# A change to a kernel

A Trainium2 kernel in raw Bass. Each change is traced through the code before it is run; then its result is given, and at the end why.

## The inputs

From the reference program:

~~~python
D_MODEL = 1024
BATCH = 1
SEQ = 512
DEPTH = 1
S5_GROUPS = 16
S5_GROUP_DIM = 16
S5_WIDTH = S5_GROUPS * S5_GROUP_DIM
S5_STATE = 64
S5_DT_MIN = 1e-3
S5_DT_MAX = 1e-1
MLSTM_HEADS = 4
MLSTM_HEAD_DIM = 96
MLSTM_WIDTH = MLSTM_HEADS * MLSTM_HEAD_DIM
MLSTM_CHUNK = 128
CONV_WIDTH = 4
FOX_HEADS = 6
FOX_HEAD_DIM = 64
FOX_WIDTH = FOX_HEADS * FOX_HEAD_DIM
FOX_BLOCK = 128
N_BRANCHES = 3
FFN_HIDDEN = -(-8 * D_MODEL // (3 * 256)) * 256
EPS = 1e-6
IN_SIZES = (S5_WIDTH,
            MLSTM_WIDTH,
            MLSTM_WIDTH,
            MLSTM_WIDTH,
            MLSTM_HEADS,
            MLSTM_HEADS,
            FOX_WIDTH,
            FOX_WIDTH,
            FOX_WIDTH,
            FOX_HEADS,
            N_BRANCHES * D_MODEL)
N_IN = S5_WIDTH + 3 * MLSTM_WIDTH + 2 * MLSTM_HEADS + 3 * FOX_WIDTH + FOX_HEADS + N_BRANCHES * D_MODEL
kernel_name = 'hybrid_s5_mlstm_fox_adaln'
~~~

The reference program's inputs, by name, type and shape:

~~~text
x: float32 [1, 512, 1024]
c: float32 [1, 1024]
mod_w: float32 [1, 1024, 6144]
mod_b: float32 [1, 6144]
norm1_g: float32 [1, 1024]
norm2_g: float32 [1, 1024]
w_in: float32 [1, 1024, 5646]
b_in: float32 [1, 5646]
s5_a_re: float32 [1, 16, 64]
s5_a_im: float32 [1, 16, 64]
s5_log_dt: float32 [1, 16]
s5_b_re: float32 [1, 16, 64, 16]
s5_b_im: float32 [1, 16, 64, 16]
s5_c_re: float32 [1, 16, 16, 64]
s5_c_im: float32 [1, 16, 16, 64]
s5_d: float32 [1, 256]
s5_w_glu: float32 [1, 256, 256]
mlstm_conv_w: float32 [1, 4, 384]
mlstm_conv_b: float32 [1, 384]
mlstm_wq: float32 [1, 4, 96, 96]
mlstm_wk: float32 [1, 4, 96, 96]
mlstm_norm_g: float32 [1, 384]
w_up_s5: float32 [1, 256, 1024]
w_up_mlstm: float32 [1, 384, 1024]
w_up_fox: float32 [1, 384, 1024]
w_out: float32 [1, 1024, 1024]
ffn_w1: float32 [1, 1024, 2816]
ffn_w3: float32 [1, 1024, 2816]
ffn_w2: float32 [1, 2816, 1024]
final_g: float32 [1024]
~~~

## The kernel

This version passes the check below. Parts that the changes do not touch are left out, as marked.

~~~python
import math
from contextlib import ExitStack
import concourse.bass as bass
from concourse import mybir
F32 = mybir.dt.float32
F32R = mybir.dt.float32r
I32 = mybir.dt.int32
ALU = mybir.AluOpType
ACT = mybir.ActivationFunctionType
AX = mybir.AxisListType
P = 128
D = 1024
KB = D // P
L = 512
NT = L // P
# ... lines 16 to 19 left out
NS5 = S5W // GD * NST // P
MH, MD = 4, 96
MW = MH * MD
FH, FD = 6, 64
FW = FH * FD
NEG = -1.0e30
MAGIC = 1.5 * 2.0 ** 23
TWO_PI = 2.0 * math.pi
# ... lines 28 to 33 stand in the diff
OFF_FQ = OFF_MF + MH
OFF_FF = OFF_FQ + 3 * FW
# ... lines 36 to 41 left out
NA = len(A_CHUNKS)
COL0 = {"u": 0, "mqk": OFF_MQK, "mv": OFF_MQK + MW, "mo": OFF_MQK + 2 * MW,
        "fq": OFF_FQ, "fk": OFF_FQ + FW, "fv": OFF_FQ + 2 * FW, "g": OFF_G}
V_N1, V_N2, V_MOD, V_BIN, V_CW, V_CB, V_NG, V_D = 0, 8, 16, 64, 108, 120, 123, 126
VB = {"u": 0, "mqk": 2, "mv": 5, "mo": 8, "fq": 11, "fk": 14, "fv": 17, "g": 20}
S_UP = NA
S_OUT = S_UP + KB
S_F1 = S_OUT + KB
# ... lines 50 to 53 left out
PJ = [0, 512, 896, 1152]
def bcast(ap, n):
    return ap.unsqueeze(2).broadcast_to([ap.shape[0], ap.shape[1], n])
def build(nc, x, c, mod_w, mod_b, norm1_g, norm2_g, w_in, b_in, a_re, a_im, log_dt, b_re, b_im,
# ... lines 58 to 60 left out
    with es:
        base = (nc.sbuf_base + 127) // 128 * 128
        KiB = 1024
        def at(name, shape, dt, kib):
            return nc.alloc_sbuf_tensor_at(name, shape, dt, offset=base + int(kib * KiB))
        def sem(name):
            return es.enter_context(nc.semaphore(name))
        small = [0.0]
        def sm(name, cols, dt=F32, parts=P):
            t = at(name, [parts] + list(cols), dt, small[0])
            size = 4
            for n in cols:
                size *= n
            small[0] += (size + 31) // 32 * 32 / KiB
            return t
        ident = sm("ident", [P])
        negmask = sm("negmask", [P])
        ones = sm("ones", [P])
        vec = sm("vec", [P])
        s5c = sm("s5c", [P])
        modc = sm("modc", [48])
        gs1 = sm("gs1", [KB])
        gs2 = sm("gs2", [KB])
        cf = sm("cf", [KB])
        sp = sm("sp", [26, NS5])
        spi = sm("spi", [NS5], I32)
        th_hi_r = sm("th_hi_r", [NS5], F32R)
        fbias = sm("fbias", [1])
        bq8 = sm("bq8", [3])
        ngh = sm("ngh", [3])
        ssq = sm("ssq", [NT])
        rstd = sm("rstd", [NT])
# ... lines 93 to 98 stand in the diff
        gt = sm("gt", [NT, 36])
        emt = sm("emt", [NT, MH])
        mden = sm("mden", [2, NT])
        mrms = sm("mrms", [NT * MH])
# ... lines 103 to 106 left out
        h_hi = at("h_hi", [P, KB, L], F32R, 7)
        h_lo = at("h_lo", [P, KB, L], F32R, 23)
# ... lines 109 to 115 left out
        tab_c = at("tab_c", [P, NS5, L], F32, 67)
        tab_s = at("tab_s", [P, NS5, L], F32, 83)
# ... lines 118 to 120 left out
        xnT = at("xnT", [P, KB, L], F32, 99)
        hs = at("hs", [P, 2, L], F32, 121)
# ... lines 123 to 129 left out
        X = 131
# ... lines 131 to 134 left out
        tmpa = at("tmpa", [P, 2, L], F32, X + 6.5)
        ctmp = at("ctmp", [P, L], F32, X + 11.5)
        tpos = at("tpos", [P, L], F32, X + 11.5)
# ... lines 138 to 141 left out
        bpad = at("bpad", [P, 2176], F32, X + 21.5)
        pf = at("pf", [P, 2, L], F32, X + 21.5)
        pt = at("pt", [P, 2, L], F32, X + 25.5)
        Z = X + 29.5
# ... lines 146 to 154 left out
        modB = at("modB", [P, 2, KB, 512], F32, Z)
        fcum = at("fcum", [10, L], F32, Z + 36.125)
        rows1 = at("rows1", [P, P], F32, Z + 36.125)
        rows2 = at("rows2", [P, P], F32, Z + 36.625)
# ... lines 159 to 165 stand in the diff
        tmpp = at("tmpp", [P, L], F32, Z + 44.125)
        macc = at("macc", [P, 2, 256], F32, Z + 44.125)
        modrow = at("modrow", [1, 2, 512], F32, Z + 32.125)
        assert Z + 46.125 <= 207.5
# ... lines 170 to 177 left out
        XT = Z + 12.125
        xtok2 = at("xtok2", [P, NT, D], F32, XT)
        xT = at("xT", [P, KB, L], F32, XT + 16)
# ... lines 181 to 184 left out
        htmp = at("htmp", [P, 4, L], F32, 123)
        htm2 = at("htm2", [P, 4, L], F32, 131)
# ... lines 187 to 189 left out
        sil = at("sil", [P, 2, L], F32, 159)
        aa = at("aa", [P, 2, L], F32, 163)
# ... lines 192 to 197 stand in the diff
        assert 171 <= XT
        ps = [es.enter_context(nc.psum_tensor(f"bank{i}", [P, 512], F32)) for i in range(8)]
        s_const = sem("constants_ready")
# ... lines 201 to 213 left out
        dve_step = sem("dve_step")
# ... lines 215 to 218 left out
        s_modd = sem("mod_first_summed_dve")
# ... lines 220 to 225 left out
        s_modmm = sem("mod_piece_multiplied")
# ... lines 227 to 229 left out
        s_modc = sem("mod_columns_ready")
        s_ssq = sem("x_square_sums")
        s_std = sem("std_ready")
        s_xn = sem("x_normalised")
# ... lines 234 to 245 stand in the diff
        s_btc = sem("s5_b_copied")
# ... lines 247 to 260 left out
        s_rt = sem("token_rows_ready")
# ... lines 262 to 272 left out
        s_ms = sem("mlstm_scores")
# ... lines 274 to 284 left out
        s_nft = sem("fox_forget_rows")
# ... lines 286 to 298 left out
        s_x2t = sem("x_retransposed")
# ... lines 300 to 305 left out
        s_sq = sem("squares_ready")
# ... lines 307 to 315 stand in the diff
        s_alo = sem("act_lo_ready")
# ... lines 317 to 323 left out
        def win_cols(kind, i):
            c0 = COL0[kind] + P * i
# ... lines 326 to 342 left out
        assert S_F1 % 4 == 1 and S_F2 % 4 == 1
        (DT, MAG, EM1, ANG, TH, KQ, SN, SH, CM1, PP, QQ, DEN, CR, CI, T1, T2, THP, TLO, POL,
         T3) = range(20)
# ... lines 346 to 357 stand in the diff
            sp_.dma_start(rows2[96:104, :], row_view(c[0], 8)).then_inc(s_rows, 16)
# ... lines 359 to 361 left out
            for src, n, r in ROWS1[5:]:
                sp_.dma_start(rows1[r:r + n, :], src).then_inc(s_rows1, 16)
# ... lines 364 to 398 left out
            for e in range(2 * KB):
# ... lines 400 to 413 left out
                for d in range(12):
# ... lines 415 to 420 left out
                    if d >= 4:
# ... lines 422 to 428 stand in the diff
            with sp_.Fori(0, NF // 2) as i:
                for u in range(4):
                    s = S_F1 + u
# ... lines 432 to 451 left out
        def _(pool):
# ... lines 453 to 461 left out
            nc.gpsimd.iota(tpos[:], pattern=[[1, L]], base=0, channel_multiplier=0,
                           allow_small_or_imprecise_dtypes=True).then_inc(s_const, 1)
            nc.gpsimd.memset(wqk[:], 0.0).then_inc(s_pad, 1)
            T, TS = nc.gpsimd.tensor_tensor, nc.gpsimd.tensor_scalar
# ... lines 466 to 468 left out
            T(w0, w0, bcast(cf[:], 512), ALU.mult).then_inc(s_modp, 1)
# ... lines 470 to 496 stand in the diff
            for i in range(NS5):
                s_, c_ = tab_s[:, i], tab_c[:, i]
                pool.wait_ge(s_buc, i + 1)
                pool.wait_ge(s_tab, 2 * (i + 1))
# ... lines 501 to 507 left out
            for h in range(MH):
                for j in range(NT):
                    pool.wait_ge(s_mp, NT * h + j + 1)
                    dst = pm[:, PJ[j]:PJ[j] + P]
                    nc.gpsimd.affine_select(out=dst, in_=dst, compare_op=ALU.is_ge, fill=0.0, base=0,
                                            pattern=[[1, P]], channel_multiplier=-1).then_inc(s_mk, 1)
            for e in range(2, 18):
# ... lines 515 to 520 left out
                if 0 <= n < KB:
                    pool.wait_ge(s_up, 3 * (n + 1))
                    b = n % 2
                    T(mt[b][:, 0], mt[b][:, 0], mt[b][:, 1], ALU.add).then_inc(s_sum, 1)
                    pool.wait_ge(s_sum, 2 * n + 1)
                    T(mt[b][:, 0], mt[b][:, 0], mt[b][:, 2], ALU.add).then_inc(s_sum, 1)
                n = e - 11
                if n >= 1:
                    pool.wait_ge(s_sq, n + 1)
                    if n == 1:
                        T(sqa[:], sq[:, 0], sq[:, 1], ALU.add).then_inc(s_sqa, 1)
# ... lines 532 to 544 stand in the diff
                T(g2w[:, :, 0:n], g2w[:, :, 0:n], bcast(cf[:], n), ALU.mult).then_inc(s_g2, 1)
                for half in (4, 2, 1):
                    step2 += 1
                    pool.wait_ge(s_g2, step2)
                    dst = g2w[:, 0:half, 0:n] if half > 1 else g2a[:, c0:c0 + n]
# ... lines 550 to 552 left out
                    T(dst, a, b, ALU.add).then_inc(s_g2, 1)
# ... lines 554 to 564 left out
        def _(act):
            steps = [0]
            def link(ins):
                steps[0] += 1
                ins.then_inc(act_step, 1)
                act.wait_ge(act_step, steps[0])
# ... lines 571 to 581 left out
            A(rstd[:], ssq[:], ACT.Sqrt, bias=epst[:, 0:1], scale=1.0 / D).then_inc(s_std, 1)
            act.wait_ge(s_scal, 1)
# ... lines 584 to 596 stand in the diff
                    act.wait_ge(w_mm, s - 2)
                A(whi[:, s % 3], raw[:, s % 4], ACT.Copy).then_inc(w_hi, 1)
            def evac(s):
                kind, i = A_CHUNKS[s]
                src = ps[s % 2]
                act.wait_ge(w_mm, s + 1)
                if kind == "f":
                    act.wait_ge(s_small, 16 * 16)
                    A(fz[:], src[0:36, :], ACT.Identity, bias=fbias[0:36, 0:1]).then_inc(s_evac, 1)
# ... lines 606 to 608 left out
                if kind in ("u", "mqk", "fk"):
                    dst = {"u": y5, "mqk": mqk, "fk": kf}[kind]
# ... lines 611 to 619 left out
                elif kind == "fq":
                    act.wait_ge(s_pad, 4)
                    A(qpad[0:FD, 2 * i, :], src[0:FD, :], ACT.Identity, bias=bq8[0:FD, i:i + 1],
                      scale=FD ** -0.5)
# ... lines 624 to 650 left out
            def fox_exp(n):
# ... lines 652 to 655 left out
                ln = P * (t + 1)
                A(pf[:, n % 2, 0:ln], ps[3 + n % 2][:, 0:ln], ACT.Exp, bias=nmx[:, n % 2:n % 2 + 1],
                  accum_out=rsum[:, n:n + 1]).then_inc(s_fe, 1)
            def fox_hi(t):
                act.wait_ge(s_foc, t + 1)
                A(yf_hi[:, :, t * P:(t + 1) * P], fox[:, :, t * P:(t + 1) * P], ACT.Copy).then_inc(s_yhi, 1)
            def row_copy(n):
                act.wait_ge(s_mrow, n + 1)
                A(modrow[:, n], ps[4 + n][0:1, :], ACT.Copy).then_inc(s_mrowc, 1)
            for k in range(KB):
                act.wait_ge(s_xt, k + 1)
                A(xnT[:, k], ps[k % 4][:], ACT.Copy).then_inc(s_xnc, 1)
            table(0)
# ... lines 669 to 689 stand in the diff
                    A(lf[:], lf[:], ACT.Ln, bias=1.0).then_inc(s_ln, 1)
                if t - 3 in S5_AT:
                    i = S5_AT.index(t - 3)
# ... lines 693 to 695 left out
                    else:
                        act.wait_ge(s_hlo, KB)
# ... lines 698 to 773 left out
                n = t - S_OUT - 3
                if 0 <= n < KB:
                    act.wait_ge(s_col, n + 1)
# ... lines 777 to 787 stand in the diff
            for s in range(S_F1, S_F1 + 2):
# ... lines 789 to 800 stand in the diff
            def silu_pair(i, u):
                n = i * 2 + u
                act.wait_ge(w_mm, n * 2 + (S_F1 + 1))
                A(sil[:, u], ps[2 * u][:], ACT.Silu).then_inc(s_sil, 1)
                act.wait_ge(s_h2, n + (KB + 1))
                A(a_hi[:, bass.ds(n, 1), :].rearrange("p a b -> p (a b)"), aa[:, u], ACT.Copy).then_inc(s_ahi, 1)
# ... lines 807 to 848 left out
        def _(dve):
            V = nc.vector
            steps = [0]
            def link(ins):
                steps[0] += 1
                ins.then_inc(dve_step, 1)
                dve.wait_ge(dve_step, steps[0])
# ... lines 856 to 866 left out
            def c_(n):
                return sp[:, n]
            are, aim, ldt = s5c[:, 0:8], s5c[:, 32:40], s5c[:, 64:72]
            def tt(o, a, b, op):
                link(V.tensor_tensor(o, a, b, op))
            def ts(o, a, s1, s2, op0, op1=None):
                link(V.tensor_scalar(o, a, s1, s2, op0, op1) if op1 is not None
                     else V.tensor_scalar(o, a, s1, None, op0))
            def stt(o, a, s1, b, op0, op1):
                link(V.scalar_tensor_tensor(out=o, in0=a, scalar=s1, in1=b, op0=op0, op1=op1))
# ... lines 877 to 897 left out
            tt(c_(ANG), c_(DT), aim, ALU.mult)
            ts(c_(KQ), c_(ANG), 1.0 / TWO_PI, MAGIC, ALU.mult, ALU.add)
            ts(c_(KQ), c_(KQ), MAGIC, None, ALU.subtract)
            for part in (C1, C2, C3):
# ... lines 902 to 911 stand in the diff
                V.tensor_scalar(xtok[:, t], xtok[:, t], rstd[:, t:t + 1], None, ALU.mult).then_inc(s_xn, 1)
            dve.wait_ge(t_rows, 2)
            V.tensor_copy(vec[:], ps[5][:, 0:P]).then_inc(t_cols, 1)
            dve.wait_ge(t_cols, 2)
            fq0 = V_BIN + VB["fq"]
            V.tensor_scalar(bq8[:], vec[:, fq0:fq0 + 3], FD ** -0.5, None, ALU.mult).then_inc(s_halfb, 1)
            V.tensor_scalar(ngh[:], vec[:, V_NG:V_NG + 3], 0.5, None, ALU.mult).then_inc(s_halfb, 1)
            g0, o0 = V_BIN + VB["g"], V_BIN + VB["mo"]
            V.tensor_scalar(hb[:, 0:24], vec[:, g0:g0 + 24], 0.5, None, ALU.mult).then_inc(s_halfb, 1)
# ... lines 921 to 942 left out
            def spread(t, q, ut, half):
                b0 = (q * NS5 + 4 * ut) * P
# ... lines 945 to 947 left out
            for q in range(2):
                tt(b3[0], bsrc[:, q], cr, ALU.mult)
                tt(b3[1], bsrc[:, 1 - q], ci, ALU.mult)
                for ut in range(2):
                    for half in range(2):
                        rows = slice(64 * half, 64 * half + 64)
                        V.tensor_tensor(spread(bpad, q, ut, half), b3[0][rows, 4 * ut:4 * ut + 4],
# ... lines 955 to 975 stand in the diff
                dve.wait_ge(s_ct, 1)
# ... lines 977 to 989 stand in the diff
            ts(w2m[:, 0], w2m[:, 0], cf[:, 0:1], None, ALU.mult)
            for k in range(1, KB):
# ... lines 992 to 995 left out
                else:
# ... lines 997 to 1003 stand in the diff
                                ALU.subtract).then_inc(w_lo, 1)
            lo(0)
            lo(1)
            dve.wait_ge(s_mod1, 4)
            V.tensor_tensor(modc[:, 0:16], ps[7][:, 0:16], vec[:, V_MOD:V_MOD + 16], ALU.add).then_inc(s_modc, 1)
            dve.wait_ge(s_modc, 1)
            V.scalar_tensor_tensor(out=gs1[:], in0=modc[:, 8:16], scalar=1.0, in1=vec[:, V_N1:V_N1 + 8],
                                   op0=ALU.add, op1=ALU.mult).then_inc(s_modc, 1)
# ... lines 1012 to 1021 stand in the diff
                if i >= 2:
                    dve.wait_ge(s_ymm, i - 1)
                pr, pi = pa[:, i % 2, 0], pa[:, i % 2, 1]
                link(V.tensor_tensor(pr, tab_c[:, i], bu[:, 0], ALU.mult))
# ... lines 1026 to 1042 left out
            def forget_rows():
# ... lines 1044 to 1047 left out
                link(V.tensor_tensor_scan(fcum[:], ones[0:10, 0:1].broadcast_to([10, L]), lf[:], 0.0,
                                          ALU.mult, ALU.add))
                link(V.tensor_copy(rt[0:MH, :], fz[32:36, :]))
                link(V.tensor_tensor(rt[0:MH, :], rt[0:MH, :], fcum[0:MH, :], ALU.subtract))
# ... lines 1052 to 1058 stand in the diff
                    return vec[:, V_CW + 3 * tap + i:V_CW + 3 * tap + i + 1]
                link(V.tensor_scalar(cx[:, i], mqk[:, i], wc(3), vec[:, V_CB + i:V_CB + i + 1],
# ... lines 1061 to 1077 left out
            def m_weight(h):
                for j in range(NT):
                    dve.wait_ge(s_ms, NT * h + j + 1)
                    dve.wait_ge(s_me, NT * h + j + 1)
                    b, c0 = m_bank[j]
# ... lines 1083 to 1109 left out
                                       op0=ALU.add, op1=ALU.mult).then_inc(s_hm, 1)
            def nft_row(t):
# ... lines 1112 to 1119 stand in the diff
                dve.wait_ge(s_fs, n + 1)
                if n >= 2:
# ... lines 1122 to 1125 left out
            def fox_out(t):
                dve.wait_ge(s_fe, FH * (t + 1))
                link(V.reciprocal(rinv[:, FH * t:FH * t + FH], rsum[:, FH * t:FH * t + FH]))
# ... lines 1129 to 1134 stand in the diff
            def fox_out_copy(t):
                dve.wait_ge(s_fot, t + 1)
                V.tensor_copy(fox[:, :, t * P:(t + 1) * P],
                              ps[5][:, 0:FW].rearrange("p (i n) -> p i n", n=P)).then_inc(s_foc, 1)
            def fox_lo(t):
                dve.wait_ge(s_yhi, 5 + t + 1)
                sl = slice(t * P, (t + 1) * P)
                V.tensor_tensor(yf_lo[:, :, sl], fox[:, :, sl], yf_hi[:, :, sl].bitcast(F32),
                                ALU.subtract).then_inc(s_ylo, 1)
            def merge_lo(n):
                dve.wait_ge(s_mhi, n + 1)
                V.scalar_tensor_tensor(out=m_lo[:, n], in0=mt[n % 2][:, 0], scalar=0.5,
                                       in1=m_hi[:, n].bitcast(F32), op0=ALU.mult,
                                       op1=ALU.subtract).then_inc(s_mlo, 1)
            def residual(n, bank, g0):
# ... lines 1150 to 1161 stand in the diff
                    dve.wait_ge(s_rtt, 1)
                    V.tensor_copy(gt[:].rearrange("p t n -> p (t n)"), ps[6][:, 0:NT * 36]).then_inc(s_gt, 1)
# ... lines 1164 to 1174 left out
                if t in (14, 22):
                    ut = (t - 14) // 8
# ... lines 1177 to 1195 left out
                if t == 38:
                    for i in range(2):
                        dve.wait_ge(s_yhi, i + 1)
                        V.scalar_tensor_tensor(out=ys_lo[:, i], in0=y5[:, i], scalar=0.5,
                                               in1=ys_hi[:, i].bitcast(F32), op0=ALU.mult,
                                               op1=ALU.subtract).then_inc(s_ylo, 1)
# ... lines 1202 to 1206 left out
                if t == 42:
                    for i in range(3):
                        dve.wait_ge(s_yhi, 2 + i + 1)
# ... lines 1210 to 1217 stand in the diff
                    fox_max(2 * p + 1)
                if t in (39, 42, 45):
# ... lines 1220 to 1241 left out
                        merge_lo(n)
                if t == S_OUT + 3:
# ... lines 1244 to 1249 stand in the diff
                        dve.wait_ge(s_modc, 3)
                        dve.wait_ge(s_x2c, KB)
                    dve.wait_ge(w_mm, S_OUT + n + 1)
                    residual(n, n % 2, 16)
                for d in range(12):
                    if MOD_AT[d] == t - S_UP - 2:
                        dve.wait_ge(s_mhalf, d + 1)
                        if d >= 2:
                            dve.wait_ge(s_modmm, d - 1)
                        V.tensor_reduce(macc[:, d % 2], modr[MOD_SLOT[d]][:, 0:4].rearrange("p k n -> p n k"),
                                        AX.X, ALU.add).then_inc(s_mred, 1)
            for n in range(S_F1 - 3 - S_OUT, KB):
# ... lines 1262 to 1287 stand in the diff
                dve.wait_ge(s_sil, n + 1)
                dve.wait_ge(w_mm, n * 2 + (S_F1 + 2))
                V.tensor_tensor(aa[:, u], sil[:, u], ps[2 * u + 1][:], ALU.mult).then_inc(s_h2, 1)
                dve.wait_ge(s_h2, n + (KB + 1))
                dve.wait_ge(s_ahi, n + 1)
                V.tensor_tensor(dst(a_lo), aa[:, u], dst(a_hi).bitcast(F32), ALU.subtract).then_inc(s_alo, 1)
# ... lines 1294 to 1336 left out
        def _(pe):
# ... lines 1338 to 1366 left out
            def mod_columns(j, rows):
                for i in range(4):
                    ins = mm(ps[7][:, 4 * j + i:4 * j + i + 1], rows[:, i * P:(i + 1) * P],
                             ones[0:rows.shape[0], 0:1], start=True, stop=True)
                ins.then_inc(s_mod1, 1)
# ... lines 1372 to 1382 stand in the diff
                b_transposes(g)
            pe.wait_ge(s_modp, 4)
# ... lines 1385 to 1399 stand in the diff
            def s5_bu(i):
                if i == 0:
                    pe.wait_ge(s_btc, 4)
                    pe.wait_ge(s_evac, A_CHUNKS.index(("u", 1)) + 1)
# ... lines 1404 to 1406 left out
                mm(ps[4][:], bT[:, 1, i, :], y5[:, i // 4], start=True, stop=True).then_inc(s_bu, 1)
            def s5_y(i):
# ... lines 1409 to 1414 left out
                for q in range(2):
                    b0 = (q * NS5 + i) * P
# ... lines 1417 to 1442 left out
            def m_scores(h):
                if h:
                    pe.wait_ge(s_md, NT * h)
                else:
# ... lines 1447 to 1453 stand in the diff
                for j in range(NT):
                    b, c0 = {0: (3, 0), 1: (4, 0), 3: (4, 384), 2: (7, 0)}[j]
                    mm(ps[b][:, c0:c0 + L - P * j], kr[:, h % 2, j * P:(j + 1) * P], qr[:, h % 2, j * P:L],
                       start=True, stop=True).then_inc(s_ms, 1)
            def m_numerators(h):
# ... lines 1459 to 1462 left out
                for t in range(NT):
                    for j in range(t + 1):
                        c0 = PJ[j] + P * (t - j)
# ... lines 1466 to 1486 left out
            def fox_scores(n):
                t, h = divmod(n, FH)
                ln = P * (t + 1)
                pe.wait_ge(s_nft, t + 1)
                if n >= 2:
                    pe.wait_ge(s_fe, n - 1)
                else:
# ... lines 1494 to 1500 stand in the diff
            def fox_transposes(n, outs):
# ... lines 1502 to 1505 left out
                else:
                    pe.wait_ge(s_mh, MH)
# ... lines 1508 to 1578 left out
            for s in range(NA):
# ... lines 1580 to 1585 stand in the diff
                    ins = split_mm(ps[s % 2][:], whi[:, s % 3, k], wlo[:, s % 4, k], h_hi[:, k], h_lo[:, k],
# ... lines 1587 to 1591 left out
            def late_mod(e):
                for d in range(12):
                    if MOD_AT[d] == e:
# ... lines 1595 to 1601 stand in the diff
                s = S_UP + n
# ... lines 1603 to 1654 left out
            mm(ps[2][:], ones[:], dg[:].rearrange("p t n -> p (t n)"), start=True, stop=True).then_inc(s_rb, 1)
            with pe.Fori(0, NF // 2) as i:
                for u in range(2):
                    for w in range(2):
                        s = S_F1 + 2 * u + w
                        pe.wait_ge(w_lo, i * 4 + (s + 1))
                        if w == 0:
# ... lines 1662 to 1668 stand in the diff
            pe.wait_ge(s_g2, 12)
            for m in range(KB):
                ins = mm(ps[7][:, 16 + m:17 + m], g2a[:, m * P:(m + 1) * P], ones[:, 0:1], start=True, stop=True)
# ... lines 1672 to 1686 left out
            for g in range(2 * NT):
                half, t = divmod(g, NT)
# ... lines 1689 to 1720 left out
~~~

## The check

Each version is built for the chip and then run in the instruction-level simulator with its race detector on. The run must end, and the outputs must be finite and agree with the reference within bounds. A version can fail by a data race, a semaphore race, a deadlock, NaN or inf, wrong values, a read of memory that it has not written, or a refusal by the build. The simulator fills memory that was never written with NaN and refuses most reads of bytes that still belong to an earlier tile. The race detector takes semaphore waits and drains, with what follows from them, as order. Queue order serves between TensorE's matmuls and transposes, except in the row-tile case below; on another engine it does not order a compute instruction's write after an earlier compute instruction's read, whatever the distance. It also counts as data races, when nothing orders them, two engines on one PSUM bank and 32-partition quadrant, reads included; two matmuls from different row tiles of one tiling mode into one bank and quadrant; and two Pool instructions in which different Q7 cores both read or both write the same 16 partitions, the cores being counted from each operand's start partition. A wait on an engine's compute instruction covers its earlier compute instructions. Most reads of SBUF or PSUM bytes last written under another tensor's name are refused, padding included.

## Change 1, to the kernel above

~~~diff
--- before.py
+++ after.py
@@ -28,6 +28,7 @@
 C1 = 6.28125
 C2 = 0.0019352436065673828
 C3 = TWO_PI - C1 - C2
+TURN = 6.2831850
 OFF_MQK = S5W
 OFF_MI = S5W + 3 * MW
 OFF_MF = OFF_MI + MH
@@ -93,6 +94,7 @@
         epst = sm("epst", [1])
         halfpi = sm("halfpi", [1])
         warm = sm("warm", [1])
+        sel = sm("sel", [10], F32R)
         warm2 = sm("warm2", [1])
         ldt2 = sm("ldt2", [2])
         hb = sm("hb", [27])
@@ -159,7 +161,8 @@
         negm = at("negm", [MH, L], F32, Z + 38.125)
         bsrc = at("bsrc", [P, 2, NS5, GD], F32, Z + 38.125)
         bbar = at("bbar", [P, 2, NS5 * GD], F32, Z + 39.125)
-        nft = at("nft", [10, 2, L], F32, Z + 40.125)
+        nft = at("nft", [42, 2, L], F32R, Z + 40.125)
+        negr = at("negr", [36, L], F32R, Z + 42.125)
         tmpc = at("tmpc", [P, L], F32, Z + 40.125)
         cdup = at("cdup", [P, 2, 2, 2, NST], F32, Z + 42.125)
         fo = at("fo", [P, FW], F32, Z + 44.125)
@@ -192,6 +195,7 @@
         sq2 = at("sq2", [P, 2, L], F32, 159)
         sqa2 = at("sqa2", [P, L], F32, 163)
         gfin = at("gfin", [P, D], F32, 167)
+        x1g = at("x1g", [P, KB, L], F32, XT)
         g2w = at("g2w", [P, KB, 384], F32, XT + 4)
         g2a = at("g2a", [P, D], F32, XT)
         otok = at("otok", [P, NT, D], F32, 71)
@@ -234,12 +238,12 @@
         s_xt = sem("x_transposed")
         s_xnc = sem("x_transposed_copied")
         s_hhi = sem("h_hi_ready")
+        s_hs = sem("h_in_float32")
         s_hlo = sem("h_lo_ready")
         s_evac = sem("w_in_chunk_out")
         s_scal = sem("s5_scalar_inputs")
         s_trig = sem("s5_trig")
         s_ang = sem("s5_angles")
-        s_angp = sem("s5_angle_steps_pool")
         s_tab = sem("s5_tables")
         s_bpad = sem("s5_b_placed")
         s_bt = sem("s5_b_transposed")
@@ -307,9 +311,12 @@
         s_sqa = sem("squares_accumulated")
         s_sqmm = sem("squares_summed")
         s_dg = sem("rstd_diagonal")
+        s_gs2 = sem("scale2_ready")
+        s_x1g = sem("x1_scaled")
         s_rb = sem("rstd_broadcast")
         s_h2 = sem("x1_and_act_products")
-        s_hf = sem("h2_in_float32")
+        s_hf = sem("h2_hi_ready")
+        s_hlop = sem("h2_lo_ready_pool")
         s_halfb = sem("scaled_biases_ready")
         s_sil = sem("silu_ready")
         s_ahi = sem("act_hi_ready")
@@ -346,12 +353,12 @@
         S5_AT = [3 + 2 * i for i in range(NS5)]
         MQK_AT = [18 + 3 * h for h in range(MH)]
         FOX_AT = 31
-        TAB0 = 4
         MOD_AT = (3, 4, 5, 7, 8, 9, 10, 11, 11, 12, 12, 13)
         MOD_SLOT = (0, 1, 2, 3, 4, 5, 2, 6, 7, 8, 3, 4)
-        MOD_BASE = 2 * KB * P
+        MOD_COL = (2048, 2304, 2560, 2816, 4096, 4352, 4608, 4864, 3072, 3328, 3584, 3840)
+        H2_POOL = (2, 5)
+        BT_BANK = (2, 3, 6, 1)
         FBANK = (0, 1, 2, 3, 7, 4, 5, 0)
-        ANG_STEPS = 9
         @block.sync
         def _(sp_):
             sp_.wait_ge(s_zero, 1)
@@ -422,7 +429,7 @@
                         sp_.wait_ge(s_mprod, d - 3)
                     if MOD_SLOT[d] in MOD_SLOT[:d]:
                         sp_.wait_ge(s_mred, MOD_SLOT[:d].index(MOD_SLOT[d]) + 1)
-                    c0 = MOD_BASE + 256 * d
+                    c0 = MOD_COL[d]
                     sp_.dma_start(modr[MOD_SLOT[d]][:], mod_w[:, c0:c0 + 256].rearrange("(k p) n -> p k n", p=P)
                                   ).then_inc(m_loaded[d % 4], 16)
             sp_.dma_start(gfin[:], final_g.rearrange("(a n) -> a n", a=1).broadcast_to([P, D])).then_inc(s_gf, 16)
@@ -470,27 +477,6 @@
             for n, half in enumerate((4, 2, 1)):
                 pool.wait_ge(s_modp, n + 1)
                 T(w0[:, 0:half], w0[:, 0:half], w0[:, half:2 * half], ALU.add).then_inc(s_modp, 1)
-            pool.wait_ge(s_scal, 3)
-            step = 0
-            def then_wait(ins, last=False):
-                nonlocal step
-                step += 1
-                ins.then_inc(s_angp, 1)
-                if not last:
-                    pool.wait_ge(s_angp, step)
-            for i in range(TAB0, NS5):
-                ta, r, u = tab_s[:, i], tab_c[:, i], tmpp[:]
-                then_wait(TS(ta, tpos[:], sp[:, THP, i:i + 1], MAGIC, ALU.mult, ALU.add))
-                TS(r, ta, MAGIC, -C1, ALU.subtract, ALU.mult).then_inc(s_angp, 1)
-                step += 1
-                then_wait(TS(u, tpos[:], th_hi_r[:, i:i + 1].bitcast(F32), None, ALU.mult))
-                then_wait(T(r, r, u, ALU.add))
-                then_wait(TS(u, ta, MAGIC, -(C2 + C3), ALU.subtract, ALU.mult))
-                then_wait(T(r, r, u, ALU.add))
-                then_wait(TS(u, tpos[:], sp[:, TLO, i:i + 1], None, ALU.mult))
-                then_wait(T(r, r, u, ALU.add))
-                then_wait(TS(r, r, -3.1415925, 3.1415925, ALU.max, ALU.min), True)
-            assert step == ANG_STEPS * (NS5 - TAB0)
             pool.wait_ge(s_mod1, 4)
             nc.gpsimd.memset(vm[:, :, :, MD], 1.0).then_inc(s_pad, 1)
             nc.gpsimd.memset(qpad[:], 0.0).then_inc(s_pad, 1)
@@ -532,13 +518,13 @@
                     else:
                         pool.wait_ge(s_sqa, n - 1)
                         T(sqa[:], sqa[:], sq[:, n % 2], ALU.add).then_inc(s_sqa, 1)
-            for k in range(KB):
+            for k in H2_POOL:
                 pool.wait_ge(s_hf, k + 1)
-                T(h_lo[:, k], htm2[:, k % 4], h_hi[:, k].bitcast(F32), ALU.subtract).then_inc(s_hlo, 1)
+                T(h_lo[:, k], htm2[:, k % 4], h_hi[:, k].bitcast(F32), ALU.subtract).then_inc(s_hlop, 1)
             step2 = 0
             for blk, c0 in enumerate(range(0, D, 384)):
                 n = min(384, D - c0)
-                pool.wait_ge(s_x2t, KB)
+                pool.wait_ge(s_h2, KB)
                 pool.dma_start(g2w[:, :, 0:n], mod_w[:, 5 * D + c0:5 * D + c0 + n].rearrange("(k p) n -> p k n", p=P)
                                ).then_inc(s_g2l, 16)
                 pool.wait_ge(s_g2l, 16 * (blk + 1))
@@ -584,13 +570,10 @@
             A(sp[:, SN], sp[:, TH], ACT.Sin).then_inc(s_trig, 1)
             A(sp[:, SH], sp[:, TH], ACT.Sin, scale=0.5).then_inc(s_trig, 1)
             def table(i):
-                if i < TAB0:
-                    act.wait_ge(s_ang, i + 1)
-                else:
-                    act.wait_ge(s_angp, ANG_STEPS * (i - TAB0 + 1))
-                A(tab_s[:, i], tab_c[:, i], ACT.Sin).then_inc(s_tab, 1)
+                act.wait_ge(s_ang, i + 1)
+                A(tab_s[:, i], tab_c[:, i], ACT.Sin, scale=TURN).then_inc(s_tab, 1)
                 link(A(tab_c[:, i], tab_c[:, i], ACT.Abs))
-                A(tab_c[:, i], tab_c[:, i], ACT.Sin, bias=halfpi[:, 0:1], scale=-1.0).then_inc(s_tab, 1)
+                A(tab_c[:, i], tab_c[:, i], ACT.Sin, bias=halfpi[:, 0:1], scale=-TURN).then_inc(s_tab, 1)
             def hi(s):
                 act.wait_ge(w_loaded[s % 4], SLOT_LOADS[s])
                 if s >= 3:
@@ -669,21 +652,25 @@
             row_copy(0)
             hi(0)
             hi(1)
-            table(1)
             row_copy(1)
             act.wait_ge(s_modc, 2)
             for k in range(KB):
-                A(h_hi[:, k], xnT[:, k], ACT.Identity, bias=modc[:, k:k + 1],
-                  scale=gs1[:, k:k + 1]).then_inc(s_hhi, 1)
+                b, g = modc[:, k:k + 1], gs1[:, k:k + 1]
+                if k % 2:
+                    if k >= 3:
+                        act.wait_ge(s_hlo, k - 1)
+                    A(hs[:, 1], xnT[:, k], ACT.Identity, bias=b, scale=g).then_inc(s_hs, 1)
+                A(h_hi[:, k], xnT[:, k], ACT.Identity, bias=b, scale=g).then_inc(s_hhi, 1)
+            hi(2)
             for t in range(1, S_F1):
-                if t >= 2:
+                if t >= 3:
                     hi(t)
                 if 3 <= t < NA + 3:
                     evac(t - 3)
                 if 11 <= t < 17:
                     v_copy(t - 11)
-                if t + 1 < NS5:
-                    table(t + 1)
+                if t < NS5:
+                    table(t)
                 if t == 4:
                     link(A(lf[:], fz[0:10, :], ACT.Abs))
                     link(A(lf[:], lf[:], ACT.Exp, scale=-1.0))
@@ -777,11 +764,18 @@
                     if n >= 2:
                         act.wait_ge(s_sqa, max(1, n - 2))
                     A(sq[:, n % 2], xT[:, n], ACT.Square).then_inc(s_sq, 1)
+            def scaled(n):
+                A(x1g[:, n], xT[:, n], ACT.Copy, scale=gs2[:, n:n + 1]).then_inc(s_x1g, 1)
+            act.wait_ge(s_gs2, 1)
+            act.wait_ge(s_x2t, KB)
+            A(warm[:], epst[:], ACT.Sqrt)
+            for n in range(S_F1 - 3 - S_OUT):
+                scaled(n)
             for n in range(S_F1 - 3 - S_OUT, KB):
                 act.wait_ge(s_col, n + 1)
                 act.wait_ge(s_sqa, n - 2)
                 A(sq[:, n % 2], xT[:, n], ACT.Square).then_inc(s_sq, 1)
-            A(warm[:], epst[:], ACT.Sqrt)
+                scaled(n)
             act.wait_ge(s_sqmm, 1)
             A(rstd[:], ps[6][:, 0:NT], ACT.Sqrt, bias=epst[:, 0:1], scale=1.0 / D).then_inc(s_std, 1)
             act.wait_ge(w_mm, S_F1)
@@ -789,12 +783,11 @@
                 act.wait_ge(w_loaded[s % 4], SLOT_LOADS[s])
                 A(whi4[:, s % 4], raw[:, s % 4], ACT.Copy).then_inc(w_hi, 1)
             for k in range(KB):
-                b, g = modc[:, 24 + k:25 + k], gs2[:, k:k + 1]
+                b = modc[:, 24 + k:25 + k]
                 act.wait_ge(s_h2, k + 1)
-                if k >= 4:
-                    act.wait_ge(s_hlo, KB + k - 3)
-                A(htm2[:, k % 4], htmp[:, k % 4], ACT.Identity, bias=b, scale=g)
-                A(h_hi[:, k], htmp[:, k % 4], ACT.Identity, bias=b, scale=g).then_inc(s_hf, 1)
+                if k in H2_POOL:
+                    A(htm2[:, k % 4], htmp[:, k % 4], ACT.Identity, bias=b)
+                A(h_hi[:, k], htmp[:, k % 4], ACT.Identity, bias=b).then_inc(s_hf, 1)
             for s in range(S_F1 + 2, S_F1 + 4):
                 act.wait_ge(w_loaded[s % 4], SLOT_LOADS[s])
                 A(whi4[:, s % 4], raw[:, s % 4], ACT.Copy).then_inc(w_hi, 1)
@@ -902,10 +895,23 @@
                 stt(c_(ANG), c_(KQ), -part, c_(ANG), ALU.mult, ALU.add)
             V.tensor_scalar(c_(TH), c_(ANG), -3.1415925, 3.1415925, ALU.max, ALU.min).then_inc(s_scal, 1)
             dve.wait_ge(s_scal, 1)
-            link(V.tensor_copy(th_hi_r[:], c_(TH)))
-            th_hi = th_hi_r[:].bitcast(F32)
-            V.tensor_tensor(c_(TLO), c_(TH), th_hi, ALU.subtract).then_inc(s_scal, 1)
-            V.tensor_scalar(c_(THP), c_(TH), 1.0 / TWO_PI, None, ALU.mult).then_inc(s_scal, 1)
+            ts(c_(THP), c_(TH), 1.0 / TWO_PI, None, ALU.mult)
+            link(V.tensor_copy(th_hi_r[:], c_(THP)))
+            f_hi = th_hi_r[:].bitcast(F32)
+            ts(c_(TLO), f_hi, -C1, None, ALU.mult)
+            tt(c_(TLO), c_(TLO), c_(TH), ALU.add)
+            for part in (C2, C3):
+                stt(c_(TLO), f_hi, -part, c_(TLO), ALU.mult, ALU.add)
+            ts(c_(TLO), c_(TLO), 1.0 / TWO_PI, None, ALU.mult)
+            def angles(i):
+                r = tab_c[:, i]
+                ts(r, tpos[:], sp[:, THP, i:i + 1], MAGIC, ALU.mult, ALU.add)
+                ts(r, r, MAGIC, None, ALU.subtract)
+                stt(r, tpos[:], f_hi[:, i:i + 1], r, ALU.mult, ALU.subtract)
+                stt(r, tpos[:], sp[:, TLO, i:i + 1], r, ALU.mult, ALU.add)
+                V.tensor_scalar(r, r, -0.5, 0.5, ALU.max, ALU.min).then_inc(s_ang, 1)
+            dve.wait_ge(s_const, 6)
+            angles(0)
             dve.wait_ge(s_std, 1)
             link(V.reciprocal(rstd[:], rstd[:]))
             for t in range(NT):
@@ -955,21 +961,10 @@
                                         b3[1][rows, 4 * ut:4 * ut + 4],
                                         ALU.add if q else ALU.subtract).then_inc(s_bpad, 1)
                 dve.wait_ge(s_bpad, 4 * (q + 1))
-            def angles(i):
-                ta, tb = tmpa[:, 0], tmpa[:, 1]
-                V.tensor_scalar(ta, tpos[:], sp[:, THP, i:i + 1], MAGIC, ALU.mult, ALU.add).then_inc(dve_step, 1)
-                steps[0] += 1
-                dve.wait_ge(dve_step, steps[0])
-                ts(tb, ta, MAGIC, -C1, ALU.subtract, ALU.mult)
-                stt(tb, tpos[:], th_hi[:, i:i + 1], tb, ALU.mult, ALU.add)
-                ts(tmpc[:], ta, MAGIC, -(C2 + C3), ALU.subtract, ALU.mult)
-                stt(tmpc[:], tpos[:], sp[:, TLO, i:i + 1], tmpc[:], ALU.mult, ALU.add)
-                tt(tb, tb, tmpc[:], ALU.add)
-                V.tensor_scalar(tab_c[:, i], tb, -3.1415925, 3.1415925, ALU.max, ALU.min).then_inc(s_ang, 1)
             def b_copy(g):
                 dve.wait_ge(s_bt, g + 1)
                 V.tensor_copy(bT[:, g // 2, 4 * (g % 2):4 * (g % 2) + 4, :].rearrange("p a b -> p (a b)"),
-                              ps[6][:]).then_inc(s_btc, 1)
+                              ps[BT_BANK[g]][:]).then_inc(s_btc, 1)
             def c_place():
                 dve.wait_ge(s_bt, 4)
                 link(V.memset(cT[:, 0:2048], 0.0))
@@ -977,13 +972,10 @@
                 for q in range(2):
                     for ut in range(2):
                         for half in range(2):
-                            src = ps[6][64 * half:64 * half + 64, (2 * q + ut) * P:(2 * q + ut + 1) * P]
+                            src = ps[4][64 * half:64 * half + 64, (2 * q + ut) * P:(2 * q + ut + 1) * P]
                             src = src.rearrange("p (j n) -> p j n", n=32)[:, :, GD * half:GD * half + GD]
                             V.tensor_scalar(spread(cT, q, ut, half), src, -1.0 if q else 1.0, None,
                                             ALU.mult).then_inc(s_ctc, 1)
-            dve.wait_ge(s_const, 6)
-            dve.wait_ge(s_scal, 3)
-            angles(0)
             w2m = modB[:, 0]
             dve.wait_ge(s_mod0[2], 16)
             dve.wait_ge(s_cf, 1)
@@ -997,7 +989,7 @@
                     ins.then_inc(s_modd, 1)
             for g in range(4):
                 b_copy(g)
-            angles(1)
+            c_place()
             def lo(s):
                 dve.wait_ge(w_hi, s + 1)
                 V.tensor_tensor(wlo[:, s % 4], raw[:, s % 4], whi[:, s % 3].bitcast(F32),
@@ -1012,10 +1004,16 @@
             dve.wait_ge(s_modc, 2)
             dve.wait_ge(s_xnc, KB)
             for k in range(KB):
-                link(V.tensor_scalar(hs[:, k % 2], xnT[:, k], gs1[:, k:k + 1], modc[:, k:k + 1],
-                                     ALU.mult, ALU.add))
+                if k % 2:
+                    dve.wait_ge(s_hs, k // 2 + 1)
+                else:
+                    if k:
+                        dve.wait_ge(s_hlo, k - 1)
+                    link(V.tensor_scalar(hs[:, 0], xnT[:, k], gs1[:, k:k + 1], modc[:, k:k + 1],
+                                         ALU.mult, ALU.add))
                 dve.wait_ge(s_hhi, k + 1)
                 V.tensor_tensor(h_lo[:, k], hs[:, k % 2], h_hi[:, k].bitcast(F32), ALU.subtract).then_inc(s_hlo, 1)
+            lo(2)
             def s5_first(i):
                 dve.wait_ge(s_buc, i + 1)
                 dve.wait_ge(s_tab, 2 * (i + 1))
@@ -1052,7 +1050,13 @@
                 link(V.tensor_tensor_scan(negm[:], rt[0:MH, :], rt[0:MH, :], 0.0, ALU.max, ALU.max))
                 link(V.tensor_tensor(rt[32:36, :], negm[:], fcum[0:MH, :], ALU.add))
                 link(V.tensor_scalar(rt[32:36, :], rt[32:36, :], -1.0, None, ALU.mult))
-                V.tensor_scalar(negm[:], negm[:], -1.0, None, ALU.mult).then_inc(s_rt, 1)
+                link(V.tensor_scalar(negm[:], negm[:], -1.0, None, ALU.mult))
+                link(V.tensor_scalar(negr[:], ones[0:36, 0:1].broadcast_to([36, L]), 0.0, None, ALU.mult))
+                link(V.tensor_copy(negr[0:MH, :], negm[:]))
+                link(V.tensor_tensor(negr[32:36, :], negm[:], negr[0:MH, :].bitcast(F32), ALU.subtract))
+                link(V.tensor_scalar(sel[0:42, :], ones[0:42, 0:1].broadcast_to([42, 10]), 0.0, None, ALU.mult))
+                link(V.tensor_copy(sel[0:10, :], ident[0:10, 0:10]))
+                V.tensor_copy(sel[32:42, :], ident[32:42, 32:42]).then_inc(s_rt, 1)
             def conv(i):
                 dve.wait_ge(s_evac, A_CHUNKS.index(("mqk", i)) + 1)
                 def wc(tap):
@@ -1112,8 +1116,16 @@
                 if t >= 2:
                     dve.wait_ge(s_fs, FH * (t - 1))
                 ln = P * (t + 1)
-                V.tensor_scalar(nft[:, t % 2, 0:ln], fcum[:, 0:ln], fcum[:, P * t:P * t + 1], -1.0,
-                                ALU.subtract, ALU.mult).then_inc(s_nft, 1)
+                if t == 0:
+                    dve.wait_ge(s_ms, NT * MH)
+                    link(V.tensor_scalar(nft[:], ones[0:42, 0:2].unsqueeze(2).broadcast_to([42, 2, L]), 0.0, None,
+                                         ALU.mult))
+                else:
+                    dve.wait_ge(s_nft, t)
+                v, n_hi = tmpp[0:10, 0:ln], nft[0:10, t % 2, 0:ln]
+                link(V.tensor_scalar(v, fcum[:, 0:ln], fcum[:, P * t:P * t + 1], -1.0, ALU.subtract, ALU.mult))
+                link(V.tensor_copy(n_hi, v))
+                V.tensor_tensor(nft[32:42, t % 2, 0:ln], v, n_hi.bitcast(F32), ALU.subtract).then_inc(s_nft, 1)
             def fox_max(n):
                 t, h = divmod(n, FH)
                 b = ps[3 + n % 2]
@@ -1129,6 +1141,8 @@
                 dve.wait_ge(s_fv, FH * (t + 1))
                 if t:
                     dve.wait_ge(s_fot, t)
+                else:
+                    dve.wait_ge(s_nft, NT)
                 V.tensor_tensor(fo[:].rearrange("p (h n) -> p h n", n=FD),
                                 ps[6][:, 0:FW].rearrange("p (h n) -> p h n", n=FD),
                                 bcast(rinv[:, FH * t:FH * t + FH], FD), ALU.mult).then_inc(s_fo, 1)
@@ -1150,12 +1164,10 @@
                 V.scalar_tensor_tensor(out=xT[:, n], in0=ps[bank][:], scalar=modc[:, g0 + n:g0 + n + 1],
                                        in1=xT[:, n], op0=ALU.mult, op1=ALU.add).then_inc(s_col, 1)
             for t in range(1, S_F1):
-                if t >= 2:
+                if t >= 3:
                     lo(t)
-                if t == 1:
-                    c_place()
-                if t in (1, 2):
-                    angles(t + 1)
+                if t < NS5:
+                    angles(t)
                 if t == 5:
                     forget_rows()
                 if t == 8:
@@ -1210,8 +1222,8 @@
                         V.scalar_tensor_tensor(out=ym_lo[:, i], in0=hm[:, i], scalar=ngh[:, i:i + 1],
                                                in1=ym_hi[:, i].bitcast(F32), op0=ALU.mult,
                                                op1=ALU.subtract).then_inc(s_ylo, 1)
-                if t in (30, 33, 36, 39):
-                    nft_row((t - 30) // 3)
+                if t in (32, 34, 36, 39):
+                    nft_row({32: 0, 34: 1, 36: 2, 39: 3}[t])
                 p = t - FOX_AT - 3
                 if 0 <= p < 12:
                     fox_max(2 * p)
@@ -1244,6 +1256,11 @@
                     dve.wait_ge(s_modmm, 4)
                     V.tensor_tensor(modc[:, 16:24], ps[5][:, 0:8], vec[:, V_MOD + 16:V_MOD + 24],
                                     ALU.add).then_inc(s_modc, 1)
+                if t == S_UP + MOD_AT[7] + 3:
+                    dve.wait_ge(s_modmm, 8)
+                    link(V.tensor_tensor(modc[:, 32:40], ps[7][:, 0:8], vec[:, V_MOD + 32:V_MOD + 40], ALU.add))
+                    V.scalar_tensor_tensor(out=gs2[:], in0=modc[:, 32:40], scalar=1.0, in1=vec[:, V_N2:V_N2 + 8],
+                                           op0=ALU.add, op1=ALU.mult).then_inc(s_gs2, 1)
                 n = t - S_OUT - 3
                 if 0 <= n < KB:
                     if n == 0:
@@ -1262,26 +1279,33 @@
                 dve.wait_ge(w_mm, S_OUT + n + 1)
                 residual(n, n % 2, 16)
             dve.wait_ge(s_modmm, 12)
-            V.tensor_tensor(modc[:, 24:40], ps[7][:, 0:16], vec[:, V_MOD + 24:V_MOD + 40],
+            V.tensor_tensor(modc[:, 24:32], ps[4][:, 0:8], vec[:, V_MOD + 24:V_MOD + 32],
                             ALU.add).then_inc(s_modc, 1)
-            dve.wait_ge(s_modc, 4)
-            link(V.scalar_tensor_tensor(out=gs2[:], in0=modc[:, 32:40], scalar=1.0, in1=vec[:, V_N2:V_N2 + 8],
-                                        op0=ALU.add, op1=ALU.mult))
+            def h2_lo(k):
+                dve.wait_ge(s_hf, k + 1)
+                V.scalar_tensor_tensor(out=h_lo[:, k], in0=htmp[:, k % 4], scalar=modc[:, 24 + k:25 + k],
+                                       in1=h_hi[:, k].bitcast(F32), op0=ALU.add, op1=ALU.subtract
+                                       ).then_inc(s_hlo, 1)
             def lo4(s):
                 dve.wait_ge(w_hi, s + 1)
                 V.tensor_tensor(wlo[:, s % 4], raw[:, s % 4], whi4[:, s % 4].bitcast(F32),
                                 ALU.subtract).then_inc(w_lo, 1)
-            lo4(S_F1)
-            lo4(S_F1 + 1)
             dve.wait_ge(s_std, 2)
             link(V.reciprocal(rstd[:], rstd[:]))
             V.tensor_tensor(dg[:], ident[:].unsqueeze(1).broadcast_to([P, NT, P]), bcast(rstd[:], P),
                             ALU.mult).then_inc(s_dg, 1)
+            lo4(S_F1)
             dve.wait_ge(s_rb, 1)
             for k in range(KB):
+                dve.wait_ge(s_x1g, k + 1)
                 if k >= 4:
                     dve.wait_ge(s_hf, k - 3)
-                V.tensor_tensor(htmp[:, k % 4], xT[:, k], ps[2][:], ALU.mult).then_inc(s_h2, 1)
+                    dve.wait_ge(s_hlo, KB + k - 3 - sum(j <= k - 4 for j in H2_POOL))
+                V.tensor_tensor(htmp[:, k % 4], x1g[:, k], ps[2][:], ALU.mult).then_inc(s_h2, 1)
+                if k and k - 1 not in H2_POOL:
+                    h2_lo(k - 1)
+            h2_lo(KB - 1)
+            lo4(S_F1 + 1)
             lo4(S_F1 + 2)
             lo4(S_F1 + 3)
             def act_product(n, u, dst):
@@ -1372,11 +1396,10 @@
             def b_transposes(g):
                 q, ut = divmod(g, 2)
                 pe.wait_ge(s_bpad, 8)
-                if g:
-                    pe.wait_ge(s_btc, g)
+                pe.wait_ge(s_xnc, KB)
                 for j in range(4):
                     b0 = (q * NS5 + 4 * ut + j) * P
-                    ins = tr(ps[6][:, j * P:(j + 1) * P], bpad[:, b0:b0 + P], ident[:])
+                    ins = tr(ps[BT_BANK[g]][:, j * P:(j + 1) * P], bpad[:, b0:b0 + P], ident[:])
                 ins.then_inc(s_bt, 1)
             mod_as_row(0, modA[:, 1], [s_mod0[1]])
             for g in range(4):
@@ -1385,15 +1408,14 @@
             mod_columns(0, modA[:, 0, 0])
             pe.wait_ge(s_mrowc, 1)
             mod_columns(1, modrow[:, 0])
-            pe.wait_ge(s_modd, 1)
-            mod_columns(2, modB[:, 0, 0])
-            pe.wait_ge(s_btc, 4)
             pe.wait_ge(s_s5w, 16 * 6)
             for q in range(2):
                 for ut in range(2):
                     c0 = (2 * q + ut) * P
-                    ins = tr(ps[6][:, c0:c0 + P], cdup[:, q, ut].rearrange("p a b -> p (a b)"), ident[:])
+                    ins = tr(ps[4][:, c0:c0 + P], cdup[:, q, ut].rearrange("p a b -> p (a b)"), ident[:])
             ins.then_inc(s_ct, 1)
+            pe.wait_ge(s_modd, 1)
+            mod_columns(2, modB[:, 0, 0])
             mod_as_row(1, modB[:, 1], s_mod0[3:5])
             pe.wait_ge(s_mrowc, 2)
             mod_columns(3, modrow[:, 1])
@@ -1447,7 +1469,7 @@
                     pe.wait_ge(s_vc, 6)
                     pe.wait_ge(s_ypre, 2)
                     pe.wait_ge(s_buc, NS5)
-                mm(ps[6][:], ident[0:MH, h:h + 1].broadcast_to([MH, P]), negm[:], start=True, stop=True)
+                mm(ps[6][:], sel[0:36, h:h + 1].broadcast_to([36, P]), negr[:], start=True, stop=True)
                 pe.wait_ge(s_mqkc, 2 * (h + 1))
                 if h:
                     pe.wait_ge(s_mp, NT * h)
@@ -1494,7 +1516,7 @@
                     pe.wait_ge(s_mp, NT * MH)
                     pe.wait_ge(s_evac, A_CHUNKS.index(("fk", 2)) + 1)
                 b = ps[3 + n % 2][:, 0:ln]
-                mm(b, ident[0:10, MH + h:MH + h + 1].broadcast_to([10, P]), nft[:, t % 2, 0:ln],
+                mm(b, sel[0:42, MH + h:MH + h + 1].broadcast_to([42, P]), nft[:, t % 2, 0:ln],
                    start=True, stop=False)
                 mm(b, qpad[:, h, t * P:(t + 1) * P], kf[:, h // 2, 0:ln], start=False,
                    stop=True).then_inc(s_fs, 1)
@@ -1580,6 +1602,8 @@
                 pe.wait_ge(w_lo, s + 1)
                 if s >= 2:
                     pe.wait_ge(s_evac, s - 1)
+                elif s == 1:
+                    pe.wait_ge(s_btc, 4)
                 for k in range(KB):
                     if s == 0:
                         pe.wait_ge(s_hlo, k + 1)
@@ -1595,7 +1619,7 @@
                         pe.wait_ge(s_mred, d + 1)
                         for i in range(2):
                             col = 2 * d + i
-                            dst = ps[5][:, col:col + 1] if col < 8 else ps[7][:, col - 8:col - 7]
+                            dst = ps[(5, 7, 4)[col // 8]][:, col % 8:col % 8 + 1]
                             ins = mm(dst, macc[:, d % 2, i * P:(i + 1) * P], ones[:, 0:1], start=True, stop=True)
                         ins.then_inc(s_modmm, 1)
             for n in range(KB):
@@ -1662,7 +1686,10 @@
                             pe.wait_ge(s_h2, i * 2 + (KB - 1 + u))
                         for k in range(KB):
                             if u == 0 and w == 0:
-                                pe.wait_ge(s_hlo, KB + k + 1)
+                                if k in H2_POOL:
+                                    pe.wait_ge(s_hlop, H2_POOL.index(k) + 1)
+                                else:
+                                    pe.wait_ge(s_hlo, KB + k + 1 - sum(j < k for j in H2_POOL))
                             ins = split_mm(ps[2 * u + w][:], whi4[:, s % 4, k], wlo[:, s % 4, k], h_hi[:, k],
                                            h_lo[:, k], k == 0, k == KB - 1)
                         ins.then_inc(w_mm, 1)
~~~

### Trace

1. Hunks in order.
- `TURN`; `sel` [P,10] F32R; `nft` becomes [42,2,L] F32R; `negr` [36,L] at Z+42.125; `x1g` at XT.
- Semaphores: `s_hs`, `s_gs2`, `s_x1g`, `s_hlop` added; `s_angp` removed.
- `MOD_COL`, `H2_POOL`, `BT_BANK = (2, 3, 6, 1)`; the mod_w DMA reads `MOD_COL[d]`.
- Pool: angle loop removed; `h_lo` only for k = 2, 5; the g2w DMA waits on `s_h2`.
- ACT: `table` in turns; odd `hs[:, 1]`; `hi(2)` moved; `scaled`; bias-only second norm.
- DVE: `angles` in place on `tab_c`; `b_copy` reads `BT_BANK`; `c_place` reads ps[4] and moves earlier; h loop; `negr`, `sel`; `nft_row` in hi/lo form through `tmpp`; `gs2` earlier; `h2_lo`.
- PE: B transposes into four banks; C transposes into ps[4], now before `mod_columns(2)`; selector matmuls; `s_btc` wait at s = 1; late mod banks (5, 7, 4); split `h_lo` waits.

2. Do the layouts overlap? `nft` holds 2·512·4 = 4096 bytes, Z+40.125 to Z+44.125. `negr` holds 2048 bytes, Z+42.125 to Z+44.125, on top of `nft[:, 1]`. `negr` is read by the first matmul of `m_scores(h)`, whose later matmuls raise `s_ms`. `nft_row(0)` waits `s_ms >= NT * MH` = 16 before zeroing `nft`, and TensorE keeps queue order, so that overlap is closed. `tmpp`, `fo` and `macc` share Z+44.125; `fox_out(0)` waits `s_nft >= NT` before writing `fo`, which covers the last read of `v`. The next `nft_row` waits `s_nft >= t` before rewriting `v`.

3. `angles(0)`: DVE waits `s_const >= 6` for `tpos`; every step is linked, and the last raises `s_ang`, which `table(i)` waits on at i+1. The range is ±0.5 turns, times TURN gives ±3.1415925. `f_hi·2π + TLO·2π = TH` by the C1, C2, C3 subtraction, so the fraction is right. The removed pool block takes with it `s_scal >= 3` and `s_angp`; the removed DVE wait on `s_scal >= 3` goes with the two removed increments. ACT's `s_scal >= 1` is still met.

4. B transposes. Banks 2, 3, 1 were read by ACT's `xnT` copies of `ps[k % 4]`; `pe.wait_ge(s_xnc, KB)` closes that. Chunk s = 1 writes ps[1] after `s_btc >= 4`. Chunk s = 0 writes ps[0], which no B transpose uses. Each `b_copy(g)` waits `s_bt >= g + 1` and has its own bank.

5. Is ps[4] free when the C transposes write it? PE order: `mod_as_row(0, ...)`, B transposes, `mod_columns(0)`, `pe.wait_ge(s_mrowc, 1)`, `mod_columns(1)`, C transposes. `row_copy(n)` reads `ps[4 + n][0:1, :]`, so row 0 sits in ps[4] and row 1 in ps[5]. `s_mrowc >= 1` orders ACT's read of ps[4] before the transposes. `mod_as_row(1)` feeds ps[5], so it does not disturb `c_place`. The next printed write to ps[4] is `s5_bu`, after `s_evac` for chunk u1, which follows `w_lo` from `lo(0)`, issued on DVE after `c_place`; a wait on that instruction covers the earlier DVE reads.

6. Does the moved `c_place` form a cycle? DVE raises `s_modd`, runs four `b_copy`, then waits `s_ct >= 1`. PE reaches the C transposes after `s_modp >= 4`, `s_mrowc >= 1`, `s_s5w`; none of these needs later DVE work on printed lines. ACT's `table(0)` needs `s_ang >= 1`, raised early. No cycle shows. The address of `cT` is left out, so what its earlier memset overlays cannot be tested beyond `s_bt >= 4`.

7. First h loop. ACT k=1 writes `hs[:, 1]` (`s_hs` 1); k=3 waits `s_hlo >= 2`, DVE's k=1 read; k=7 waits 6, the k=5 read. DVE k=2 waits `s_hlo >= 1` before rewriting `hs[:, 0]`; k=6 waits 5, its k=4 read. DVE odd k waits `s_hs >= k // 2 + 1`: 1, 2, 3, 4. DVE k=1 needs only ACT k=1, so ACT k=3 proceeds.

8. `negr` and `sel`. Rows 0:4 take the rounded part, rows 32:36 the remainder; both SBUF inputs of the subtract start at partition 0, only the output at 32, as the existing `rt[32:36]` line does with inputs in one quadrant. `sel[0:10] = ident[0:10, 0:10]`, `sel[32:42]` is the same identity, the rest zero, so column h sums rows h and 32+h. `negr` overlays `cdup`, read by the C transposes; DVE waited `s_ct` in `c_place`. All rows 0:36 and 0:42 are written under their own names before the matmul. `s_rt` now rises on the last `sel` copy; the PE wait on `s_rt` before `m_scores` is left out. The selector matmul in `fox_scores` has 42 rows and the next matmul into the same bank has 128; both start at partition 0, so neither is a different row tile of one mode.

9. Late mod columns. d=0..3 give cols 0..7 in ps[5] from columns 2048..3071, matching `modc[16:24]`; d=4..7 give ps[7] from 4096..5119, matching `modc[32:40]`; d=8..11 give ps[4] from 3072..4095, matching `modc[24:32]`. With S_OUT = S_UP+8, ps[7] is read at t = S_UP+14 after `s_modmm >= 8`; MOD_AT[7] = 11 puts that product at e = 11, and its reduce at t = S_UP+13 comes earlier on DVE. No later late_mod write goes to ps[7]. ps[4] is first written at e = 11, inside the out-projection, which prints banks `n % 2`; its earlier use in the up phase is left out.

10. `x1g` spans XT to XT+16, over `xtok2`, `g2a`, `g2w`. ACT waits `s_x2t >= KB` and `s_gs2 >= 1`; `scaled(0..4)` follows the in-loop `s_col` waits, `scaled(5..7)` the tail waits. Pool waits `s_h2 >= KB`, the last DVE read of `x1g`, before the g2w DMA. That closes the alias.

11. Second h loop. `h2_lo` order is k = 0,1,3,4,6,7, so `s_hlo` reads 9,10,11,12,13,14. Before rewriting `htmp`, DVE k=4 waits 9 (h2_lo(0)); k=5 waits 10; k=6 waits 8+3−1 = 10 plus `s_hf >= 3`, ACT's reads for k=2; k=7 waits 11, h2_lo(3). PE waits: k=0→9, 1→10, 3→11, 4→12, 6→13, 7→14; k=2, 5 wait `s_hlop` 1, 2. `htm2` slots 2 and 1 are distinct and written once.

12. Does `h2_lo` read `modc[24:32]` after it is written? DVE writes it with `s_modc` to 4, and the `dve.wait_ge(s_modc, 4)` is removed. The following `link(V.reciprocal(rstd...))` waits on a later DVE instruction, which covers earlier ones. ACT's bias read follows `s_h2 >= k + 1`, also a later DVE increment. `lo4(S_F1 + 1)` now follows the loop; ACT's copies of `whi4` for `S_F1` and `S_F1 + 1` precede its k loop, and PE's first chunk (u = 0, w = 0) needs only `lo4(S_F1)`, so no cycle arises.

13. Weighing. No printed line shows a certain fault. The riskiest new access is ACT's `x1g` write over `xtok2` and the later g2w DMA over it, closed by `act.wait_ge(s_x2t, KB)` and `pool.wait_ge(s_h2, KB)`. The remaining risk is a possible race on ps[4] at e = 11 or on `cT`, both decided by lines left out. The version is expected to pass.

Verdict before the run: it passes the check (chance of passing: 62 in 100).

### Result

The version passed the check.

## Why change 1 passed

A near version failed with a data race:

~~~text
PsumBankConflict: PSUM bank conflict (core 0): DVE READ(bank7) and the earlier PE WRITE(bank7) both use PSUM bank 7, partitions 0-31, and nothing orders them: the earlier instruction is PE instruction #1840 and engine DVE is only synchronized with PE instructions through #1838.
Prior Instruction I-5470 :  PE Matmult out=[dt.float32@bank7_set+9:[[512, 128], [1, 1]]] in=[dt.float32@ones_51_set:[[128, 128], [1, 1]], dt.float32@macc_139_set+128:[[512, 128], [1, 128]]] start_tensor_calc=True stop_tensor_calc=True tile_size=(128, 128) tile_position=(0, 0)  update:S[mod_piece_multiplied]++1
[cut]
~~~

From that version to this one:

~~~diff
--- before.py
+++ after.py
@@ -1280,5 +1280,5 @@
                 residual(n, n % 2, 16)
             dve.wait_ge(s_modmm, 12)
-            V.tensor_tensor(modc[:, 24:32], ps[7][:, 8:16], vec[:, V_MOD + 24:V_MOD + 32],
+            V.tensor_tensor(modc[:, 24:32], ps[4][:, 0:8], vec[:, V_MOD + 24:V_MOD + 32],
                             ALU.add).then_inc(s_modc, 1)
             def h2_lo(k):
@@ -1620,5 +1620,5 @@
                         for i in range(2):
                             col = 2 * d + i
-                            dst = ps[5][:, col:col + 1] if col < 8 else ps[7][:, col - 8:col - 7]
+                            dst = ps[(5, 7, 4)[col // 8]][:, col % 8:col % 8 + 1]
                             ins = mm(dst, macc[:, d % 2, i * P:(i + 1) * P], ones[:, 0:1], start=True, stop=True)
                         ins.then_inc(s_modmm, 1)
~~~

The new early read of ps[7] was the weak place. The change moves the `gs2` inputs forward: DVE reads `ps[7][:, 0:8]` after `dve.wait_ge(s_modmm, 8)`, which covers only pieces d = 0..7. Pieces d = 8..11 are multiplied later, and `MOD_AT[7]` and `MOD_AT[8]` are both 11, so d = 8 follows d = 7 in the same `late_mod` call.

In the near version `ps[7][:, col - 8:col - 7]` sent d = 8 (cols 16, 17) to columns 8 and 9 of bank 7. The message names a PE write at `bank7_set+9`, from `macc_139_set+128`, raising `mod_piece_multiplied`: that is d = 8, i = 1. It is PE #1840, while DVE is synchronized only through #1838, two matmuls earlier, the end of d = 7. The DVE read is cut from the message; it is likely the `modc[:, 32:40]` sum.

The rule comes from the Trainium skill, "PSUM — Partial Sum Buffer": two engines on one bank and quadrant collide even at disjoint columns, and the check counts the same. The line `dst = ps[(5, 7, 4)[col // 8]][:, col % 8:col % 8 + 1]` keeps this version right: cols 16..23 go to ps[4], read after `s_modmm >= 12`. Before the change the `late_mod` columns in ps[7] were read once, behind that same wait at 12.

On a chip. No chip run of this version is shown, and a pass in the simulator leaves that open.

The trace in hindsight. Step 9 decided it: it mapped d = 8..11 to ps[4] and noted "No later late_mod write goes to ps[7]", the very property the near version lacked. Step 13 ranked `x1g` as the riskiest access; the evidence points instead to the early ps[7] read. The pass settles, for the simulator, the doubts on ps[4] at e = 11 and on `cT`. Steps 6, 8 and 9 rested on left-out lines (the `cT` address, the PE wait on `s_rt`, the earlier use of ps[4]); step 5 inferred the banks of `mod_as_row` from `row_copy`, and step 9 took the out-projection banks from `residual(n, n % 2, 16)`.

To carry over. When a read of part of a PSUM bank is moved earlier behind a smaller semaphore count, list every matmul past that count that still writes the same bank and quadrant; disjoint columns do not separate them.
